# A change to a kernel

A Trainium2 kernel in Tile for eight cores. Each change is traced through the code before it is run; then its result is given, and at the end why.

## The inputs

From the reference program:

~~~python
D_MODEL = 1024
BATCH = 1
SEQ = 1024
DEPTH = 1
D_MIX = D_MODEL
HY_WIDTH = D_MIX // 4
LRU_WIDTH = D_MIX // 4
MLA_HEADS = 8
MLA_V_DIM = (D_MIX - HY_WIDTH - LRU_WIDTH) // MLA_HEADS
MLA_NOPE_DIM = MLA_V_DIM
MLA_ROPE_DIM = MLA_V_DIM // 2
MLA_KV_LORA = 4 * MLA_V_DIM
MLA_Q_LORA = 12 * MLA_V_DIM
ROPE_THETA = 10000.0
Q_BLOCK = 128
HY_ORDER = 2
HY_SHORT_CONV = 3
HY_POS_EMB = 33
HY_FILTER_FFN = 64
HY_FAST_DECAY = 0.3
HY_SLOW_DECAY = 1.5
HY_DECAY_TARGET = 1e-2
LRU_BLOCKS = 4
LRU_BLOCK_WIDTH = LRU_WIDTH // LRU_BLOCKS
LRU_CONV = 4
LRU_C = 8.0
N_EXPERTS = 16
EC_CAPACITY_FACTOR = 2
EXPERT_FF = D_MODEL
EPS = 1e-5
IN_SIZES = [(HY_ORDER + 1) * HY_WIDTH, LRU_WIDTH, LRU_WIDTH, MLA_Q_LORA, MLA_KV_LORA, MLA_ROPE_DIM]
N_IN = sum(IN_SIZES)
IN_SPLITS = [int(v) for v in np.cumsum(IN_SIZES)[:-1]]
kernel_name = "hybrid_hyena_rglru_mla_ecmoe_encoder"
F32 = jnp.float32
~~~

The reference program's inputs, by name, type and shape, before any split over the cores:

~~~text
x: bfloat16 [1, 1024, 1024]
ln_in_g: bfloat16 [1024]
ln_in_b: bfloat16 [1024]
w_in: bfloat16 [1, 1024, 2336]
hy_conv_w: bfloat16 [1, 3, 768]
hy_conv_b: bfloat16 [1, 768]
hy_ffn_w1: bfloat16 [1, 33, 64]
hy_ffn_b1: bfloat16 [1, 64]
hy_sin_f1: bfloat16 [1, 64]
hy_ffn_w2: bfloat16 [1, 64, 64]
hy_ffn_b2: bfloat16 [1, 64]
hy_sin_f2: bfloat16 [1, 64]
hy_ffn_w3: bfloat16 [1, 64, 1024]
hy_skip: bfloat16 [1, 2, 256]
lru_conv_w: bfloat16 [1, 4, 256]
lru_conv_b: bfloat16 [1, 256]
lru_wa: bfloat16 [1, 2, 4, 64, 64]
lru_ba: bfloat16 [1, 2, 256]
lru_wx: bfloat16 [1, 2, 4, 64, 64]
lru_bx: bfloat16 [1, 2, 256]
lru_lambda: bfloat16 [1, 2, 256]
mla_q_norm_g: bfloat16 [1, 768]
mla_w_uq: bfloat16 [1, 768, 768]
mla_kv_norm_g: bfloat16 [1, 256]
mla_w_ukv: bfloat16 [1, 256, 1024]
group_norm_g: bfloat16 [1, 1024]
w_out: bfloat16 [1, 1024, 1024]
ln_mix_g: bfloat16 [1, 1024]
ln_mix_b: bfloat16 [1, 1024]
router_w: bfloat16 [1, 1024, 16]
exp_w_gate: bfloat16 [1, 16, 1024, 1024]
exp_w_up: bfloat16 [1, 16, 1024, 1024]
exp_w_down: bfloat16 [1, 16, 1024, 1024]
ln_ffn_g: bfloat16 [1, 1024]
ln_ffn_b: bfloat16 [1, 1024]
~~~

## The kernel

This version passes the check below. Parts that the changes do not touch are left out, as marked.

~~~python
import numpy as np
import ml_dtypes
from concourse import bass, mybir
NC8 = ("core_a", "core_b", "hbm")
PAIR = ("core_a", "core_b")
GRP = [list(range(8))]
DT = mybir.dt
BF, FH, F32, I32 = DT.bfloat16, DT.float16, DT.float32, DT.int32
OP = mybir.AluOpType
ACT = mybir.ActivationFunctionType
ALPHA = 2.0 ** 0.25
EPS = 1e-5
def input_shard_spec():
    return {
        "x": (None, NC8, None),
        "exp_w_gate": (None, NC8, None, None),
        "exp_w_up": (None, NC8, None, None),
        "exp_w_down": (None, NC8, None, None),
        "hy_skip": (None, None, NC8),
        "lru_ba": (None, None, NC8),
        "lru_bx": (None, None, NC8),
        "lru_lambda": (None, None, NC8),
# ... lines 23 to 27 left out
def _tables():
# ... lines 29 to 31 left out
    th = np.pi / 1024 * np.outer(n + 0.5, n + 0.5)
# ... lines 33 to 61 left out
    freqs = np.linspace(1e-4, 15, 16, dtype=f4)[None, :]
    ang = (2.0 * np.pi * ti * freqs / 1024).astype(f4)
    z = np.concatenate([t, np.cos(ang), -np.sin(ang)], axis=-1).astype(f4)
    zh = z.astype(bf)
# ... lines 66 to 75 left out
    pc = np.zeros((8, 128, 320), f4)
    pb = np.zeros((8, 64, 96), f4)
    for c in range(8):
        w_ = win[:, 32 * c:32 * c + 32]
        w_ = np.concatenate([w_[idx], w_[1023 - idx]], axis=0)
        pc[c, :, 0:256] = w_.reshape(8, 128, 32).transpose(1, 0, 2).reshape(128, 256)
        tk = slice(128 * c, 128 * c + 128)
        pc[c, :, 256:288] = np.concatenate([co[tk], co[tk]], -1)
        pc[c, :, 288:320] = np.concatenate([-si[tk], si[tk]], -1)
        o = 32 * (c % 2)
        pb[c, :, 0:64] = np.eye(64)
        pb[c, o:o + 32, 64:96] = np.eye(32)
    return qt, fc, bc.astype(hf), zs, pc, pb.astype(hf)
def kernel(tc, ins, outs, dbg=None):
    nc = tc.nc
    V, S, G, T, D = nc.vector, nc.scalar, nc.gpsimd, nc.tensor, nc.sync
# ... lines 92 to 94 left out
    def dump(name, ap):
        if dbg is not None:
            dbg(name, ap)
    def after(inst, dep, sync=True):
        tc.add_manual_dep(inst.ins, dep.ins.name, mybir.DependencyInfo(
            mybir.DependencyClass.Sync if sync else mybir.DependencyClass.NoSync, mybir.DependencyReason.DATA),
            reason="pace")
        return inst
# ... lines 103 to 105 left out
    blk = nc.s_assert_within(pid // 2, 0, 3)
    def mm(out, lhsT, rhs, start=True, stop=True):
        return T.matmul(out, lhsT=lhsT, rhs=rhs, start=start, stop=stop)
    cp = tc.sbuf_pool(name="const", bufs=1)
    cp_ = cp.__enter__()
    wp = tc.sbuf_pool(name="expw", bufs=1)
    wp_ = wp.__enter__()
    def ct(shape, dt, name, pool=None):
        return (pool or cp_).tile(shape, dt, name=name)
# ... lines 115 to 117 left out
    def big():
        cnt[0] += 1
        return pp.tile([128, 1024], F32, name="big%d" % cnt[0], tag="big", bufs=2)
    def sml():
        cnt[0] += 1
        return pp.tile([128, 512], F32, name="sml%d" % cnt[0], tag="sml", bufs=4)
    fc = ct([128, 512], F32, "fc")
    bc = ct([128, 144], FH, "bc")
    pc = ct([128, 320], F32, "pc")
    idf, iota, um = fc[:, 0:128], fc[:, 128:256], fc[:, 256:384]
    cst, ebase = fc[:, 416:448].rearrange("p (k g) -> p k g", g=8), fc[:, 402:410]
    idb, mskq, mskg = bc[:, 0:128], bc[:, 128:130], bc[:, 130:133]
    epsT = ct([128, 8], F32, "epsT")
    V.memset(epsT[:], -0.5)
    ones_b = ct([128, 1], FH, "ones_b")
    V.memset(ones_b[:], 1.0)
    x1 = ct([128, 1024], F32, "x1")
    Wg = [ct([128, 8, 1024], BF, "Wg%d" % e, wp_) for e in range(2)]
    al_cm = tc.sbuf_pool(name="al", bufs=1, side="right", reuse_waits="tile")
    al = al_cm.__enter__()
    pl_cm = tc.sbuf_pool(name="pl", bufs=1, side="right", reuse_waits="tile")
    pl = pl_cm.__enter__()
    pa_cm = tc.sbuf_pool(name="pa", bufs=1, side="right", reuse_waits="tile")
    pa = pa_cm.__enter__()
    P_ = lambda shape, dt, name, tag=None: pl.tile(shape, dt, name=name, **(dict(tag=tag) if tag else {}))
    A = lambda shape, dt, name, tag=None: pa.tile(shape, dt, name=name, **(dict(tag=tag) if tag else {}))
    L = lambda shape, dt, name, tag=None: al.tile(shape, dt, name=name, **(dict(tag=tag) if tag else {}))
    def s4(shape, dt, name):
        return pa.tile(shape, dt, name=name, tag="s4", bufs=2)
    def s2(shape, dt, name):
        return pa.tile(shape, dt, name=name, tag="s2", bufs=5)
    xt = A([128, 1024], BF, "xt")
    D.dma_start(out=xt[:], in_=ins["x"][0])
    vt = A([48, 128], BF, "vt")
    V.memset(vt[:], 0.0)
    S.dma_start(out=bc[:], in_=bc_d[:, :])
    S.dma_start(out=vt[0:8, :], in_=ins["ln_in_g"][:].rearrange("(a p) -> a p", p=128))
    S.dma_start(out=vt[8:16, :], in_=ins["ln_in_b"][:].rearrange("(a p) -> a p", p=128))
    lmb = A([128, 1], BF, "lmb")
    for h in range(2):
        G.dma_start(out=lmb[64 * h:64 * h + 64, :], in_=ins["lru_lambda"][0].rearrange("d (c o) -> (d c) o", o=1))
    zs = s4([33, 2, 1024], BF, "zs")
    D.dma_start(out=zs[:], in_=zs_d[:, :, :])
    w1t = A([33, 64], BF, "w1t")
    D.dma_start(out=w1t[:], in_=ins["hy_ffn_w1"][0])
    vf = A([4, 128], BF, "vf")
    for i, k in enumerate(["hy_ffn_b1", "hy_sin_f1", "hy_ffn_b2", "hy_sin_f2"]):
        G.dma_start(out=vf[i:i + 1, :].rearrange("o (a b) -> o a b", a=2),
                    in_=ins[k][0:1, None, :].broadcast_to([1, 2, 64]))
    w2b = A([64, 64], BF, "w2b")
    D.dma_start(out=w2b[:], in_=ins["hy_ffn_w2"][0])
    wsel = A([128, 8, 352], BF, "wsel")
    wiv = ins["w_in"][0].rearrange("(c p) n -> p c n", p=128)
    D.dma_start(out=wsel[:, :, 192:320], in_=wiv[:, :, bass.ds(pid * 128 + 1280, 128)])
    w3t = A([64, 4, 32], BF, "w3t")
    w3v = ins["hy_ffn_w3"][0].rearrange("j (g n) -> j g n", n=256)
    D.dma_start(out=w3t[:], in_=w3v[:, :, bass.ds(pid * 32, 32)])
    D.dma_start(out=pc[:], in_=pc_d[bass.ds(pid, 1)].rearrange("o p f -> (o p) f"))
    D.dma_start(out=wsel[:, :, 96:160], in_=wiv[:, :, bass.ds(blk * 64 + 768, 64)])
    D.dma_start(out=wsel[:, :, 160:192], in_=wiv[:, :, bass.ds(pid * 32 + 1024, 32)])
    D.dma_start(out=fc[:], in_=fc_d[:, :])
    D.dma_start(out=wsel[:, :, 320:352], in_=wiv[:, :, 2304:2336])
    for g in range(3):
        D.dma_start(out=wsel[:, :, 32 * g:32 * g + 32], in_=wiv[:, :, bass.ds(pid * 32 + 256 * g, 32)])
    qt = P_([128, 2, 4, 512], FH, "qt")
    ORD = [[slice(None), slice(None, None, -1)], [slice(None, None, -1), slice(None)]]
# ... lines 184 to 186 left out
    def stats(src, name, pool):
        st = pool.tile([128, 2, 6], F32, name=name + "st")
        for h in range(2):
            V.bn_stats(out=st[:, h, :], in_=src[:, 512 * h:512 * h + 512])
        mv = pool.tile([128, 2], F32, name=name + "mv")
        V.bn_aggr(out=mv[:], in_=st[:])
        rs = pool.tile([128, 1], F32, name=name + "rs")
        V.tensor_scalar_add(rs[:], mv[:, 1:2], EPS)
        G.tensor_tensor(out=rs[:], in0=rs[:], in1=epsT[:, 0:1], op=OP.pow)
        return mv, rs
    def columns(src, n, name):
        ps = sml()
        mm(ps[:, 0:n], src[0:n, :], idb[0:n, 0:n])
        out = ct([128, n], F32, name)
        V.tensor_copy(out[:], ps[:, 0:n])
        return out
    sp = A([128, 8], F32, "sp")
# ... lines 204 to 206 left out
    V.tensor_scalar(out=sp[:, 0:1], in0=lam, scalar1=-1.0, scalar2=0.0, op0=OP.mult, op1=OP.max)
    V.tensor_scalar_mul(sp[:, 1:2], lam, -1.0)
    V.tensor_tensor(out=sp[:, 1:2], in0=sp[:, 1:2], in1=lam, op=OP.min)
    G.tensor_tensor(out=sp[:, 1:2], in0=sp[:, 7:8], in1=sp[:, 1:2], op=OP.pow)
    S.activation(out=sp[:, 1:2], in_=sp[:, 1:2], func=ACT.Ln, bias=1.0)
    V.tensor_tensor(out=sp[:, 0:1], in0=sp[:, 0:1], in1=sp[:, 1:2], op=OP.add)
    V.tensor_scalar_mul(sp[:, 2:3], sp[:, 0:1], 4.0)
    V.tensor_scalar_mul(sp[:, 3:4], sp[:, 0:1], -4.0)
    S.activation(out=sp[:, 1:2], in_=sp[:, 7:8], func=ACT.Sin)
    mv, rs = stats(xt, "l0", pa)
    vc = columns(vt, 16, "vc")
    xn = A([128, 1024], FH, "xn")
# ... lines 219 to 231 left out
    def bcast(out, src, pat, gates=()):
        kw = dict(repeat=pat) if " S " not in pat.split("->")[0] else dict(rearrange=pat)
        with tc.collective(replica_groups=GRP, shared_outs=[out], sems=1) as cc:
            inc = cc.remote_dma_broadcast_einops(out, src, remote_sem=cc.sems[0], **kw)
            trig = [i for i in nc.cur_bb.bb.instructions if "RemoteDMABroadcast" in type(i).__name__ or "RemoteDMABroadcast" in str(i)[:120]][-1]
            for g in gates:
                m_ = G.memset(g, 0.0)
                tc.add_manual_dep(m_.ins, trig.name, mybir.DependencyInfo(
                    mybir.DependencyClass.NoSync, mybir.DependencyReason.DATA), reason="after the send")
            cc.wait_inc(cc.sems[0], inc, acquire=[out])
# ... lines 242 to 244 left out
    D.dma_start(out=wuq, in_=ins["mla_w_uq"][0].rearrange("(r p) n -> p r n", p=128))
    D.dma_start(out=wuk, in_=ins["mla_w_ukv"][0].rearrange("(r p) n -> p r n", p=128))
    vu = A([48, 128], BF, "vu")
    G.memset(vu[:], 0.0)
    G.dma_start(out=vu[8:14, :], in_=ins["mla_q_norm_g"][0].rearrange("(r a) -> r a", a=128))
    G.dma_start(out=vu[14:16, :], in_=ins["mla_kv_norm_g"][0].rearrange("(r a) -> r a", a=128))
    for i, k in enumerate(["lru_ba", "lru_bx"]):
        G.dma_start(out=vu[16 + i:17 + i, :].rearrange("o (h d c) -> o h d c", h=2, d=2),
                    in_=ins[k][:, None, :, :].broadcast_to([1, 2, 2, 32]))
    hw = ins["hy_conv_w"][0].rearrange("j (g n) -> j g n", n=256)
    D.dma_start(out=vu[0:3, 0:96].rearrange("j (g n) -> j g n", g=3), in_=hw[:, :, bass.ds(pid * 32, 32)])
    G.dma_start(out=vu[3:7, 0:64], in_=ins["lru_conv_w"][0])
    G.dma_start(out=vu[7:8, 0:64], in_=ins["lru_conv_b"][0:1, :])
    Dj = [P_([97, 96], BF, "Dj%d" % j) for j in range(3)]
    D.dma_start(out=Dj[1][96:97, :].rearrange("o (g n) -> o g n", g=3),
                in_=ins["hy_conv_b"][0:1].rearrange("o (g n) -> o g n", n=256)[:, :, bass.ds(pid * 32, 32)])
    pbt = A([64, 96], FH, "pbt")
    D.dma_start(out=pbt[:], in_=pb_d[bass.ds(pid, 1)].rearrange("o p f -> (o p) f"))
    wgt = A([64, 128], BF, "wgt")
    for i, k in enumerate(["lru_wa", "lru_wx"]):
        D.dma_start(out=wgt[:, 64 * i:64 * i + 64].rearrange("p (a b) -> p a b", a=2),
                    in_=ins[k][0, :, 0].rearrange("d j k -> j d k")[:, :, bass.ds(par * 32, 32)])
    skb = P_([128, 64], BF, "skb")
    G.dma_start(out=skb[:], in_=ins["hy_skip"][0].rearrange("o c -> (o c)")[None, :].broadcast_to([128, 64]))
# ... lines 269 to 272 left out
    G.dma_start(out=gsb[0:1, :, 0:32], in_=gn[0:1, 0:256].rearrange("o (r a) -> o r a", a=32))
    G.dma_start(out=gsb[1:2, :, 32:64], in_=gn[0:1, 256:512].rearrange("o (r a) -> o r a", a=32))
    G.dma_start(out=gsb[2:3, :, 64:128], in_=gn[0:1, 512:1024].rearrange("o (r a) -> o r a", a=64))
# ... lines 276 to 278 left out
    TWO_PI = float(2 * np.pi)
    MAGIC = float(1.5 * 2 ** 23)
    vfc = columns(vf, 4, "vfc")
    def sin_layer(ps, bcol, fcol, name, h):
        fs = pa.tile([128, 2], F32, name=name + "fs")
        V.tensor_scalar_mul(fs[:, 0:1], vfc[:, fcol:fcol + 1], 1.0 / TWO_PI)
        V.tensor_tensor(out=fs[:, 1:2], in0=fs[:, 0:1], in1=vfc[:, bcol:bcol + 1], op=OP.mult)
        uk = s4([128, 2, 512], F32, name + "uk")
        u, k = uk[:, 0, :], uk[:, 1, :]
        V.tensor_scalar(out=u, in0=ps, scalar1=fs[:, 0:1], scalar2=fs[:, 1:2], op0=OP.mult, op1=OP.add)
        V.tensor_scalar(out=k, in0=u, scalar1=MAGIC, scalar2=MAGIC, op0=OP.add, op1=OP.subtract)
        V.tensor_tensor(out=u, in0=u, in1=k, op=OP.subtract)
        S.activation(out=h[:], in_=u, func=ACT.Sin, scale=TWO_PI * (1 - 1e-6))
        return h
# ... lines 293 to 313 left out
    FR = P_([128, 2, 4, 128], F32, "FR")
    FG = P_([128, 4, 2, 128], FH, "FG")
    for h in range(2):
        ps = sml()
# ... lines 318 to 322 left out
        wv = pc[:, 128 * h:128 * h + 128].rearrange("p (t c) -> p t c", c=32)
        V.tensor_tensor(out=FR[:, h].rearrange("p t (g c) -> p t g c", c=32),
                        in0=ps[:].rearrange("p (t g c) -> p t g c", t=4, c=32),
                        in1=wv[:, :, None, :].broadcast_to([128, 4, 4, 32]), op=OP.mult)
    G.tensor_tensor(out=FG[:, :, 0, :], in0=FR[:, 0], in1=FR[:, 1], op=OP.add)
    G.tensor_tensor(out=FG[:, 0:2, 1, :], in0=FR[:, 0, 0:2], in1=FR[:, 1, 0:2], op=OP.subtract)
    G.tensor_tensor(out=FG[:, 2:4, 1, :], in0=FR[:, 1, 2:4], in1=FR[:, 0, 2:4], op=OP.subtract)
# ... lines 330 to 332 left out
    V.tensor_tensor(out=hb0s[:], in0=hb0[:, 0:64], in1=skb[:], op=OP.subtract)
    V.tensor_scalar_mul(hb0s[:], hb0s[:], -1.0 / 32)
    vcu = columns(vu, 19, "vcu")
# ... lines 336 to 341 left out
    def project(c0, n, h):
        ps = sml()
        for c in range(8):
            mm(ps[0:n, :].rearrange("p (r t) -> p r t", r=4), wsel[:, c, c0:c0 + n],
               xTa[:, 4 * h:4 * h + 4, c, :], c == 0, c == 7)
        return ps
    cqT = A([128, 1024], FH, "cqT")
    for h in range(2):
        ps = project(192, 128, h)
# ... lines 351 to 353 left out
    D.dma_start(out=qt[:].rearrange("p a b c -> p (a b c)"), in_=qt_d[:, :])
# ... lines 355 to 360 left out
    xg = A([32, 1024], FH, "xg")
    for h in range(2):
        ps = project(96, 96, h)
# ... lines 364 to 369 left out
    def project_hy(p_, o_, h):
        ps = project(0, 96, h)
        e_ = 511 * (1 - h)
        S.copy(p_[0:96, 1:513], (ps[0:96, ::-1] if h else ps[0:96, :]))
        S.copy(o_[0:96, 513:514], ps[0:96, e_:e_ + 1])
# ... lines 375 to 379 left out
    V.tensor_tensor(out=kr[:, 1, :], in0=kr[:, 0, :], in1=cc_, op=OP.mult)
    V.tensor_tensor(out=kr[:, 2, :].rearrange("p (a b) -> p a b", a=2),
                    in0=kr[:, 0, :].rearrange("p (a b) -> p a b", a=2)[:, ::-1, :],
                    in1=ss_.rearrange("p (a b) -> p a b", a=2), op=OP.mult)
    V.tensor_tensor(out=pay[:, :, 160:192], in0=kr[:, 1:2, :].broadcast_to([128, 8, 32]),
                    in1=kr[:, 2:3, :].broadcast_to([128, 8, 32]), op=OP.add)
# ... lines 386 to 389 left out
    S.activation(out=csq[:], in_=cqR[:], func=ACT.Square)
# ... lines 391 to 395 left out
    V.tensor_tensor(out=rr[:], in0=prs[:, 0:2], in1=fc[:, 400:402], op=OP.add)
# ... lines 397 to 408 left out
    qa = A([128, 2, 8, 32], FH, "qa")
    S.activation(out=qs[:], in_=qn, func=ACT.Copy, scale=rr[:, 0:1])
    V.tensor_scalar_mul(pay[:].rearrange("p h (g w) -> p h g w", w=96)[:, :, 1:3, 0:64],
                        pkv[:].rearrange("p (h g d) -> p h g d", g=2, d=64), rr[:, 1:2])
    qsi = G.tensor_copy(pay[:, :, 0:64], qs[:, :, 0:64])
    V.tensor_tensor(out=qa[:, 0].rearrange("p h (a b) -> p h a b", a=2),
                    in0=qs[:, :, 64:96].rearrange("p h (a b) -> p h a b", a=2)[:, :, ::-1, :],
                    in1=ss_.rearrange("p (a b) -> p a b", a=2)[:, None].broadcast_to([128, 8, 2, 16]), op=OP.mult)
    V.tensor_tensor(out=qa[:, 1], in0=qs[:, :, 64:96], in1=cc_[:, None, :].broadcast_to([128, 8, 32]), op=OP.mult)
    V.tensor_tensor(out=pay[:, :, 64:96], in0=qa[:, 0], in1=qa[:, 1], op=OP.add)
    qkv = L([128, 8, 264], FH, "qkv", "qkv")
    wo = L([128, 8, 1024], BF, "wo", "w16")
    G.memset(qkv[:, :, 256:257], 1.0)
    bcast(qkv[:, :, 0:256], pay[:, :, 0:256], A2A, gates=[Wg[0][0:1, 0, 0:1], Wg[0][0:1, 1, 0:1], Wg[0][0:1, 2, 0:1], wo[0:1, 0, 0:1], wo[32:33, 0, 0:1], wo[64:65, 0, 0:1]])
    yT = L([128, 1024], FH, "yT")
    xc = A([64, 1024], FH, "xc")
    for h in range(2):
        ps = sml()
        for j in range(4):
            mm(ps[0:64, :], Lj[:, j, :], p_lr[:, j + 512 * h:j + 512 * h + 512], j == 0, j == 3)
        S.activation(out=xc[:, 512 * h:512 * h + 512], in_=ps[0:64, :], func=ACT.Identity, bias=vcu[0:64, 7:8])
    xcr = xc[:, ::-1]
    pga, pgx, pxf = sml(), sml(), sml()
    for h in range(2):
        for d in range(2):
            m_ = (xcr if d else xc)[:, 512 * h:512 * h + 512]
            q_ = slice(64 * h + 32 * d, 64 * h + 32 * d + 32)
            mm(pga[q_, :], wgt[:, 32 * d:32 * d + 32], m_)
            mm(pgx[q_, :], wgt[:, 64 + 32 * d:96 + 32 * d], m_)
            mm(pxf[q_, :], pbt[:, 64:96], m_)
    th = s2([128, 512], F32, "th")
    thx = s2([128, 512], F32, "thx")
    S.activation(out=th[:], in_=pga[:], func=ACT.Tanh, scale=0.5, bias=sp[:, 4:5])
    S.activation(out=thx[:], in_=pgx[:], func=ACT.Tanh, scale=0.5, bias=sp[:, 5:6])
    V.scalar_tensor_tensor(out=thx[:], in0=thx[:], scalar=1.0, in1=pxf[:], op0=OP.add, op1=OP.mult)
    aa = s2([128, 512], F32, "aa")
    S.activation(out=aa[:], in_=th[:], func=ACT.Exp, scale=sp[:, 3:4], bias=sp[:, 3:4])
    S.activation(out=th[:], in_=th[:], func=ACT.Tanh, scale=sp[:, 2:3], bias=sp[:, 2:3])
    ww = s2([128, 512], F32, "ww")
    S.activation(out=ww[:], in_=aa[:], func=ACT.Square)
    V.scalar_tensor_tensor(out=ww[:], in0=ww[:], scalar=1.0, in1=th[:], op0=OP.add, op1=OP.mult)
    ge = s4([32, 1024], F32, "ge")
    after(G.tensor_tensor(out=ge[:], in0=xg[:], in1=xg[:], op=OP.mult), qsi, False)
    G.tensor_scalar(out=ge[:], in0=ge[:], scalar1=0.044715, scalar2=1.0, op0=OP.mult, op1=OP.add)
    G.tensor_tensor(out=ge[:], in0=ge[:], in1=xg[:], op=OP.mult)
    S.activation(out=ge[:], in_=ge[:], func=ACT.Tanh, scale=float(np.sqrt(2 / np.pi)))
    G.tensor_scalar(out=ge[:], in0=ge[:], scalar1=0.5, scalar2=0.5, op0=OP.mult, op1=OP.add)
    G.tensor_tensor(out=ge[:], in0=ge[:], in1=xg[:], op=OP.mult)
    S.activation(out=ww[:], in_=ww[:], func=ACT.Sqrt, scale=0.25)
    V.tensor_tensor(out=ww[:], in0=ww[:], in1=thx[:], op=OP.mult)
    hs = s2([128, 512], F32, "hs")
    ini = A([128, 1], F32, "ini")
    V.tensor_tensor_scan(out=hs[0:64, :], data0=aa[0:64, :], data1=ww[0:64, :], initial=0.0, op0=OP.mult, op1=OP.add)
    V.tensor_copy(ini[64:128, :], hs[0:64, 511:512])
    V.tensor_tensor_scan(out=hs[64:128, :], data0=aa[64:128, :], data1=ww[64:128, :], initial=ini[64:128, :],
                         op0=OP.mult, op1=OP.add)
    def lru_out():
        hsh = s2([128, 512], FH, "hsh")
        V.tensor_copy(hsh[:], hs[:])
        ply = (sml(), sml())
        for h in range(2):
            o_ = ply[h][0:32, :]
            mm(o_, idb[:, 64 * h:64 * h + 32], hsh[:], True, False)
            mm(o_, idb[:, 96 - 64 * h:128 - 64 * h], hsh[:, ::-1], False, True)
            V.tensor_tensor(out=yT[32:64, 512 * h:512 * h + 512], in0=o_, in1=ge[:, 512 * h:512 * h + 512], op=OP.mult)
    gb0 = s4([128, 2, 1024], BF, "gb0")
    for i, k in enumerate(["ln_in_g", "ln_in_b"]):
        D.dma_start(out=gb0[:, i, :], in_=ins[k][:][None, :].broadcast_to([128, 1024]))
    after(G.tensor_tensor(out=x1[:], in0=xn[:], in1=gb0[:, 0, :], op=OP.mult), qsi, False)
    G.tensor_tensor(out=x1[:], in0=x1[:], in1=gb0[:, 1, :], op=OP.add)
    qT = L([100, 1024], FH, "qT", "qT")
    kT = L([100, 1024], FH, "kT", "kT")
    m8 = L([128, 8], FH, "m8")
    yat = L([128, 8, 64], FH, "yat")
    PT = L([128, 8, 1024], FH, "PT", "t16")
    G.memset(kT[96:100, :], -1.0)
    def attention():
        for dst, off in ((qT, 0), (kT, 96)):
            pt = sml()
            ptb = pt[:].bitcast(FH)
            for r in range(8):
                T.transpose(ptb[0:96, 128 * r:128 * r + 128], qkv[:, r, off:off + 96], idb)
            (V.tensor_copy if off else S.copy)(dst[0:96, :], ptb[0:96, :])
            yield
        def scores(qb):
            ps = big()
            for h in range(2):
                mm(ps[:, 512 * h:512 * h + 512], qT[0:96, 128 * qb:128 * qb + 128], kT[0:96, 512 * h:512 * h + 512])
            V.reduce_max(out=m8[:, qb:qb + 1], in_=ps[:], axis=mybir.AxisListType.X)
        def maxima(h):
            pm = sml()
            pmb = pm[:].bitcast(FH)
            T.transpose(pmb[0:4, 0:128], m8[:, 4 * h:4 * h + 4], idb)
            V.tensor_tensor(out=qT[96:100, 512 * h:512 * h + 512].rearrange("p (a b) -> p a b", a=4),
                            in0=pmb[0:4, None, 0:128].broadcast_to([4, 4, 128]), in1=bdmv, op=OP.mult)
        def probs(h, kb):
            ps = sml()
            mm(ps[:], kT[:, 128 * kb:128 * kb + 128], qT[:, 512 * h:512 * h + 512])
            S.activation(out=PT[:, kb, 512 * h:512 * h + 512], in_=ps[:], func=ACT.Exp)
        def values(h, q, po):
            qb = 4 * h + q
            for kb in range(8):
                mm(po[:, 128 * q:128 * q + 65], PT[:, kb, 128 * qb:128 * qb + 128], qkv[:, kb, 192:257], kb == 0, kb == 7)
        def out(h, po):
            pov = po[:].rearrange("p (q d) -> p q d", d=128)
            ri = L([128, 4], F32, "ri%d" % h)
            V.reciprocal(ri[:], pov[:, :, 64])
            V.tensor_tensor(out=yat[:, 4 * h:4 * h + 4, :], in0=pov[:, :, 0:64],
                            in1=ri[:, :, None].broadcast_to([128, 4, 64]), op=OP.mult)
        def trans(h):
            pt = sml()
            ptb = pt[:].bitcast(FH)
            for q in range(4):
                T.transpose(ptb[0:64, 128 * q:128 * q + 128], yat[:, 4 * h + q, :], idb)
            S.copy(yT[64:128, 512 * h:512 * h + 512], ptb[0:64, 0:512])
        for qb in range(4):
            scores(qb)
            yield
        scores(4)
        yield
        maxima(0)
        yield
        for i in range(4):
            probs(0, 2 * i)
            yield
            probs(0, 2 * i + 1)
            if i < 3:
                scores(5 + i)
            yield
        maxima(1)
        yield
        po = sml()
        for i in range(4):
            probs(1, 2 * i)
            probs(1, 2 * i + 1)
            yield
            values(0, i, po)
            yield
        out(0, po)
        yield
        po = sml()
        for i in range(4):
            values(1, i, po)
        out(1, po)
        trans(0)
        yield
        trans(1)
        yield
    KA = P_([128, 2, 4, 2, 64], F32, "KA")
    KB = P_([128, 2, 4, 2, 64], F32, "KB")
    spt = P_([128, 4, 8, 64], F32, "spt")
    def spectra():
        for kb in range(4):
            ps = sml()
            for a in range(2):
                for b in range(4):
                    mm(ps[:, 256 * a:256 * a + 256].rearrange("p (s g) -> p s g", s=2), qt[:, a, b, 128 * kb:128 * kb + 128],
                       FG[:, b, ORD[a][kb // 2], :], b == 0, b == 3)
                if a:
                    V.tensor_tensor(out=spt[:, kb], in0=ps[:].rearrange("p (g c) -> p g c", g=8),
                                    in1=cst[:, kb, :, None].broadcast_to([128, 8, 64]), op=OP.mult)
                yield
        sv = spt[:].rearrange("p k (a s g) (o c) -> p k a s g o c", a=2, s=2, o=2)
        kv = lambda K, o, a: K[:, o, :, a, :].rearrange("p k (s c) -> p k s c", s=2)
        for o in range(2):
            G.tensor_tensor(out=kv(KA, o, 1), in0=sv[:, :, 0, :, 1, o, :], in1=sv[:, :, 1, :, 1, o, :], op=OP.add)
            G.tensor_copy(KB[:, o, :, 0, :], KA[:, o, :, 1, :])
            G.tensor_tensor(out=kv(KA, o, 0), in0=sv[:, :, 0, :, 0, o, :], in1=sv[:, :, 1, :, 0, o, :], op=OP.add)
            G.tensor_tensor(out=kv(KA, o, 0), in0=kv(KA, o, 0),
                            in1=hb0s[:, None, None, 32 * o:32 * o + 32].broadcast_to([128, 4, 2, 32]), op=OP.add)
            G.tensor_copy(KB[:, o, :, 1, :], KA[:, o, :, 0, :])
    kk = lambda j: 97 if j == 1 else 96
    hg = P_([128, 2, 4, 64], F32, "hg")
    yh = P_([128, 2, 4, 32], FH, "yh")
    def hyena():
        zs_ = P_([128, 2, 4, 32], F32, "zs0")
        zz = P_([128, 4, 2, 32], FH, "zz")
        for sl in range(2):
            pz = sml()
            pzv = pz[:].rearrange("p (t c) -> p t c", c=128)
            for b in range(4):
                c0 = 256 * (b % 2)
                for j in (1, 0, 2):
                    fwd = (b < 2) == (sl == 0)
                    a0 = c0 + j + sl if fwd else c0 + 3 - sl - j
                    mm(pzv[:, b, 0:96], (p_hy if fwd else p_hr)[0:kk(j), a0:a0 + 255:2], Dj[j][0:kk(j), :], j == 1, j == 2)
            V.tensor_copy(zs_[:, sl], pzv[:, :, 64:96])
            V.tensor_scalar_mul(hg[:, sl], pzv[:, :, 0:64], 1.0 / 64)
            yield
        V.tensor_tensor(out=zz[:, :, 0, :], in0=zs_[:, 0], in1=zs_[:, 1], op=OP.add)
        V.tensor_tensor(out=zz[:, :, 1, :], in0=zs_[:, 0], in1=zs_[:, 1], op=OP.subtract)
        yield
        for o in range(2):
            ab = sml()
            abv = ab[:].rearrange("p (k a c) -> p k a c", k=4, a=2)
            for kb in range(4):
                for a in range(2):
                    for b in range(4):
                        mm(abv[:, kb, a].rearrange("p (s c) -> p s c", s=2), qt[:, a, b, 128 * kb:128 * kb + 128],
                           zz[:, b, ORD[a][kb // 2], :], b == 0, b == 3)
                if kb % 2:
                    yield "gap" if kb == 3 else None
            tt = P_([128, 2, 4, 2, 64], F32, "tt%d" % o, "tt")
            V.tensor_tensor(out=tt[:, 0], in0=abv, in1=KA[:, o], op=OP.mult)
            V.tensor_tensor(out=tt[:, 1], in0=abv, in1=KB[:, o], op=OP.mult)
            Y = P_([128, 4, 2, 2, 32], FH, "Y%d" % o, "Y")
            yv = Y[:].rearrange("p k a s c -> p k a (s c)")
            V.tensor_tensor(out=yv[:, :, 0], in0=tt[:, 0, :, 0], in1=tt[:, 0, :, 1], op=OP.add)
            V.tensor_tensor(out=yv[:, :, 1], in0=tt[:, 1, :, 1], in1=tt[:, 1, :, 0], op=OP.subtract)
            yield "gap"
            py = sml()
            P = py[:, 0:256].rearrange("p (t s c) -> p t s c", s=2, c=32)
            for b in range(4):
                for a in range(2):
                    for kb in range(4):
                        mm(P[:, b], qt[:, a, kb, 128 * b:128 * b + 128], Y[:, kb, a, ORD[a][kb // 2], :],
                           kb == 0 and a == 0, kb == 3 and a == 1)
                if b == 1:
                    yield
            pys = P_([128, 4, 32], F32, "pys%d" % o, "pys")
            V.tensor_copy(pys[:], P[:, :, 1])
            zo_ = P_([128, 2, 4, 32], F32, "zo_%d" % o, "zo_")
            V.tensor_tensor(out=zo_[:, 0], in0=P[:, :, 0], in1=pys[:], op=OP.add)
            V.tensor_tensor(out=zo_[:, 1], in0=P[:, :, 0], in1=pys[:], op=OP.subtract)
            V.tensor_tensor(out=(yh if o else zo_)[:], in0=zo_[:], in1=hg[:, :, :, 32 * o:32 * o + 32], op=OP.mult)
            if o == 0:
                zz = P_([128, 4, 2, 32], FH, "zz1")
                V.tensor_tensor(out=zz[:, :, 0, :], in0=zo_[:, 0], in1=zo_[:, 1], op=OP.add)
                V.tensor_tensor(out=zz[:, :, 1, :], in0=zo_[:, 0], in1=zo_[:, 1], op=OP.subtract)
            yield "gap"
        pt = sml()
        ptb = pt[:].bitcast(FH)
        for sl in range(2):
            for b in range(4):
                T.transpose(ptb[0:32, 512 * sl + 128 * b:512 * sl + 128 * b + 128], yh[:, sl, b, :], idb)
        yr = yT[0:32, ::-1]
        V.tensor_copy(yT[0:32, 0:511:2], ptb[0:32, 0:256])
        V.tensor_copy(yr[:, 1:512:2], ptb[0:32, 256:512])
        V.tensor_copy(yr[:, 0:511:2], ptb[0:32, 512:768])
        V.tensor_copy(yT[0:32, 1:512:2], ptb[0:32, 768:1024])
        yield
    def step(g, n=1):
        r = None
        for _ in range(n):
            r = next(g, "end")
            if r is not None:
                break
        return r
    with tc.manual_schedule(engines={mybir.EngineType.PE}):
        att, spec, hy = attention(), spectra(), hyena()
        step(hy, 3)
        step(spec, 5)
        step(att, 2)
        for i in range(6):
            step(att, 1)
            step(spec, 1)
        while step(spec, 1) != "end":
            pass
        lru_out()
        r = None
        while True:
            a_ = step(att, 2 if r == "gap" else 1)
            r = step(hy, 2) if r != "end" else r
            if a_ == "end" and r == "end":
                break
    dump("yT", yT[:])
    pa_cm.__exit__(None, None, None)
    wov = ins["w_out"][0]
    D.dma_start(out=wo[0:32], in_=wov[0:256].rearrange("(r p) n -> p r n", p=32))
    D.dma_start(out=wo[32:64], in_=wov[256:512].rearrange("(r p) n -> p r n", p=32))
    D.dma_start(out=wo[64:128], in_=wov[512:1024].rearrange("(r p) n -> p r n", p=64))
    bl_cm = tc.sbuf_pool(name="bl", bufs=1, reuse_waits="tile")
    bl = bl_cm.__enter__()
    Wu = [ct([128, 8, 1024], BF, "Wu%d" % e, bl) for e in range(2)]
    gbc = ct([128, 4, 1024], BF, "gbc", bl)
    rwb = ct([128, 8, 16], BF, "rwb", bl)
    chain = []
    def load_w(Ws, ks):
        for W, k in zip(Ws, ks):
            for e in range(2):
                wv = ins[k][0, e].rearrange("(c p) f -> p c f", p=128)
                for q in range(8):
                    i_ = D.dma_start(out=W[e][:, q:q + 1, :], in_=wv[:, q:q + 1, :])
                    if len(chain) >= 3:
                        after(i_, chain[-3])
                    chain.append(i_)
    D.dma_start(out=rwb[:], in_=ins["router_w"][0].rearrange("(c p) e -> p c e", p=128))
    load_w((Wg,), ("exp_w_gate",))
    for i, k in enumerate(["ln_mix_g", "ln_mix_b", "ln_ffn_g", "ln_ffn_b"]):
        D.dma_start(out=gbc[:, i, :], in_=ins[k][0:1, :].broadcast_to([128, 1024]))
    load_w((Wu,), ("exp_w_up",))
    pl_cm.__exit__(None, None, None)
    bl2_cm = tc.sbuf_pool(name="bl2", bufs=1, reuse_waits="tile")
    bl2 = bl2_cm.__enter__()
    Wd = [ct([128, 8, 1024], BF, "Wd%d" % e, bl2) for e in range(2)]
    x2h = ct([128, 1024], FH, "x2h", bl2)
    load_w((Wd,), ("exp_w_down",))
    yR = L([128, 8, 128], FH, "yR", "qT")
    bcast(yR[:], yT[:].rearrange("p (s t) -> p s t", s=8), A2A)
    ysq = L([128, 8, 128], BF, "ysq", "kT")
    zb = L([128, 1024], F32, "zb", "qkv")
    st1 = L([128, 2, 6], F32, "st1")
    yn = L([128, 8, 128], FH, "yn")
    with tc.manual_schedule(engines={mybir.EngineType.PE}):
        warm2 = sml()
        def warm(n):
            for i in range(n):
                mm(warm2[:], idb, yT[:, 512 * (i % 2):512 * (i % 2) + 512])
        warm(6)
        V.tensor_tensor(out=ysq[:], in0=yR[:], in1=yR[:], op=OP.mult)
# ... lines 719 to 724 left out
        G.tensor_tensor(out=g3[:], in0=g3[:], in1=epsT[:, 0:3], op=OP.pow)
# ... lines 726 to 744 left out
    def finish_stats(st, pool, name):
        mv = pool.tile([128, 2], F32, name=name + "mv")
        V.bn_aggr(out=mv[:], in_=st[:])
        rs = pool.tile([128, 1], F32, name=name + "rs")
        V.tensor_scalar_add(rs[:], mv[:, 1:2], EPS)
        G.tensor_tensor(out=rs[:], in0=rs[:], in1=epsT[:, 0:1], op=OP.pow)
        return mv, rs
# ... lines 752 to 759 left out
    al_cm.__exit__(None, None, None)
    pb_cm = tc.sbuf_pool(name="pb", bufs=1, side="right", reuse_waits="tile")
    pb = pb_cm.__enter__()
    B = lambda shape, dt, name, tag=None: pb.tile(shape, dt, name=name, **(dict(tag=tag) if tag else {}))
# ... lines 764 to 844 left out
    def dispatch(e):
        for q in range(2):
            ps = sml()
            for i in range(4):
                d = 4 * q + i
                for tb in range(8):
                    mm(ps[:, 128 * i:128 * i + 128], x2a[:, tb, 128 * d:128 * d + 128], Sg[e][:, tb, :], tb == 0, tb == 7)
            (S.copy if q else V.tensor_copy)(xe[:, e, 4 * q:4 * q + 4, :].rearrange("p a b -> p (a b)"), ps[:])
    gcol = B([128, 2], F32, "gcol")
    ST = [B([128, 1024], FH, "ST%d" % e) for e in range(2)]
    def unsort(e):
        pgc = sml()
        for tb in range(8):
            mm(pgc[:, 0:2], Sg[e][:, tb, :], ahl[:, e, tb, :], tb == 0, tb == 7)
        V.reduce_sum(out=gcol[:, e:e + 1], in_=pgc[:, 0:2], axis=mybir.AxisListType.X)
        pst = sml()
        pstb = pst[:].bitcast(FH)
        for tb in range(8):
            T.transpose(pstb[:, 128 * tb:128 * tb + 128], Sg[e][:, tb, :], idb)
        V.tensor_copy(ST[e][:], pstb[:])
    hd = [B([128, 1024], FH, "hd%d" % e) for e in range(2)]
    ye = [B([128, 1024], FH, "ye%d" % e) for e in range(2)]
    def gate_up(e):
        pgt_, pup = big(), big()
        for W, ps in ((Wg[e], pgt_), (Wu[e], pup)):
            for f in range(8):
                for d in range(8):
                    mm(ps[:, 128 * f:128 * f + 128], W[:, d, 128 * f:128 * f + 128], xe[:, e, d, :], d == 0, d == 7)
        for h in range(2):
            cs = slice(512 * h, 512 * h + 512)
            S.activation(out=hd[e][:, cs], in_=pgt_[:, cs], func=ACT.Silu)
            V.tensor_tensor(out=hd[e][:, cs], in0=hd[e][:, cs], in1=pup[:, cs], op=OP.mult)
    def down(e, h):
        cs = slice(512 * h, 512 * h + 512)
        pdn = sml()
        for f in range(8):
            mm(pdn[:], hd[e][:, 128 * f:128 * f + 128], Wd[e][:, f, cs], f == 0, f == 7)
        S.activation(out=ye[e][:, cs], in_=pdn[:], func=ACT.Copy, scale=gcol[:, e:e + 1])
# ... lines 883 to 931 left out
~~~

## The check

Each version is built for the chip and then run in the instruction-level simulator with its race detector on. The run must end, and the outputs must be finite and agree with the reference within bounds. A version can fail by a data race, a semaphore race, a deadlock, NaN or inf, wrong values, a read of memory that it has not written, or a refusal by the build. The simulator fills memory that was never written with NaN and refuses most reads of bytes that still belong to an earlier tile. Tile gives a tile its slot at its first write; tiles of one tag take their slots in the order in which the code first writes them, while other ready work may be reordered; a deadlock over slots is found when the kernel is built.

## Change 1, to the kernel above

~~~diff
--- before.py
+++ after.py
@@ -84,7 +84,7 @@
         pc[c, :, 288:320] = np.concatenate([-si[tk], si[tk]], -1)
         o = 32 * (c % 2)
         pb[c, :, 0:64] = np.eye(64)
-        pb[c, o:o + 32, 64:96] = np.eye(32)
+        pb[c, o:o + 32, 64:96] = 0.5 * np.eye(32)
     return qt, fc, bc.astype(hf), zs, pc, pb.astype(hf)
 def kernel(tc, ins, outs, dbg=None):
     nc = tc.nc
@@ -426,45 +426,49 @@
         ps = sml()
         for j in range(4):
             mm(ps[0:64, :], Lj[:, j, :], p_lr[:, j + 512 * h:j + 512 * h + 512], j == 0, j == 3)
-        S.activation(out=xc[:, 512 * h:512 * h + 512], in_=ps[0:64, :], func=ACT.Identity, bias=vcu[0:64, 7:8])
+        V.tensor_scalar_add(xc[:, 512 * h:512 * h + 512], ps[0:64, :], vcu[0:64, 7:8])
     xcr = xc[:, ::-1]
-    pga, pgx, pxf = sml(), sml(), sml()
-    for h in range(2):
-        for d in range(2):
-            m_ = (xcr if d else xc)[:, 512 * h:512 * h + 512]
-            q_ = slice(64 * h + 32 * d, 64 * h + 32 * d + 32)
-            mm(pga[q_, :], wgt[:, 32 * d:32 * d + 32], m_)
-            mm(pgx[q_, :], wgt[:, 64 + 32 * d:96 + 32 * d], m_)
-            mm(pxf[q_, :], pbt[:, 64:96], m_)
     th = s2([128, 512], F32, "th")
     thx = s2([128, 512], F32, "thx")
-    S.activation(out=th[:], in_=pga[:], func=ACT.Tanh, scale=0.5, bias=sp[:, 4:5])
-    S.activation(out=thx[:], in_=pgx[:], func=ACT.Tanh, scale=0.5, bias=sp[:, 5:6])
-    V.scalar_tensor_tensor(out=thx[:], in0=thx[:], scalar=1.0, in1=pxf[:], op0=OP.add, op1=OP.mult)
     aa = s2([128, 512], F32, "aa")
-    S.activation(out=aa[:], in_=th[:], func=ACT.Exp, scale=sp[:, 3:4], bias=sp[:, 3:4])
-    S.activation(out=th[:], in_=th[:], func=ACT.Tanh, scale=sp[:, 2:3], bias=sp[:, 2:3])
     ww = s2([128, 512], F32, "ww")
-    S.activation(out=ww[:], in_=aa[:], func=ACT.Square)
-    V.scalar_tensor_tensor(out=ww[:], in0=ww[:], scalar=1.0, in1=th[:], op0=OP.add, op1=OP.mult)
     ge = s4([32, 1024], F32, "ge")
     after(G.tensor_tensor(out=ge[:], in0=xg[:], in1=xg[:], op=OP.mult), qsi, False)
     G.tensor_scalar(out=ge[:], in0=ge[:], scalar1=0.044715, scalar2=1.0, op0=OP.mult, op1=OP.add)
     G.tensor_tensor(out=ge[:], in0=ge[:], in1=xg[:], op=OP.mult)
-    S.activation(out=ge[:], in_=ge[:], func=ACT.Tanh, scale=float(np.sqrt(2 / np.pi)))
-    G.tensor_scalar(out=ge[:], in0=ge[:], scalar1=0.5, scalar2=0.5, op0=OP.mult, op1=OP.add)
-    G.tensor_tensor(out=ge[:], in0=ge[:], in1=xg[:], op=OP.mult)
-    S.activation(out=ww[:], in_=ww[:], func=ACT.Sqrt, scale=0.25)
-    V.tensor_tensor(out=ww[:], in0=ww[:], in1=thx[:], op=OP.mult)
+    def lru_gates():
+        pga, pgx, pxf = sml(), sml(), sml()
+        for h in range(2):
+            for d in range(2):
+                m_ = (xcr if d else xc)[:, 512 * h:512 * h + 512]
+                q_ = slice(64 * h + 32 * d, 64 * h + 32 * d + 32)
+                mm(pga[q_, :], wgt[:, 32 * d:32 * d + 32], m_)
+                mm(pgx[q_, :], wgt[:, 64 + 32 * d:96 + 32 * d], m_)
+                mm(pxf[q_, :], pbt[:, 64:96], m_)
+        S.activation(out=th[:], in_=pga[:], func=ACT.Tanh, scale=0.5, bias=sp[:, 4:5])
+        S.activation(out=thx[:], in_=pgx[:], func=ACT.Tanh, scale=0.5, bias=sp[:, 5:6])
+        V.scalar_tensor_tensor(out=thx[:], in0=thx[:], scalar=1.0, in1=pxf[:], op0=OP.add, op1=OP.mult)
+        S.activation(out=aa[:], in_=th[:], func=ACT.Exp, scale=sp[:, 3:4], bias=sp[:, 3:4])
+        S.activation(out=th[:], in_=th[:], func=ACT.Tanh, scale=sp[:, 2:3], bias=sp[:, 2:3])
+        S.activation(out=ww[:], in_=aa[:], func=ACT.Square)
+        S.activation(out=ge[:], in_=ge[:], func=ACT.Tanh, scale=float(np.sqrt(2 / np.pi)))
+    def lru_gelu():
+        G.tensor_tensor(out=ww[:], in0=ww[:], in1=thx[:], op=OP.mult)
+        G.tensor_scalar(out=ge[:], in0=ge[:], scalar1=0.5, scalar2=0.5, op0=OP.mult, op1=OP.add)
+        G.tensor_tensor(out=ge[:], in0=ge[:], in1=xg[:], op=OP.mult)
     hs = s2([128, 512], F32, "hs")
     ini = A([128, 1], F32, "ini")
-    V.tensor_tensor_scan(out=hs[0:64, :], data0=aa[0:64, :], data1=ww[0:64, :], initial=0.0, op0=OP.mult, op1=OP.add)
-    V.tensor_copy(ini[64:128, :], hs[0:64, 511:512])
-    V.tensor_tensor_scan(out=hs[64:128, :], data0=aa[64:128, :], data1=ww[64:128, :], initial=ini[64:128, :],
-                         op0=OP.mult, op1=OP.add)
+    def lru_sqrt():
+        V.scalar_tensor_tensor(out=ww[:], in0=ww[:], scalar=1.0, in1=th[:], op0=OP.add, op1=OP.mult)
+        S.activation(out=ww[:], in_=ww[:], func=ACT.Sqrt)
+    def lru_scan():
+        V.tensor_tensor_scan(out=hs[0:64, :], data0=aa[0:64, :], data1=ww[0:64, :], initial=0.0, op0=OP.mult, op1=OP.add)
+        V.tensor_copy(ini[64:128, :], hs[0:64, 511:512])
+        V.tensor_tensor_scan(out=hs[64:128, :], data0=aa[64:128, :], data1=ww[64:128, :], initial=ini[64:128, :],
+                             op0=OP.mult, op1=OP.add)
     def lru_out():
         hsh = s2([128, 512], FH, "hsh")
-        V.tensor_copy(hsh[:], hs[:])
+        S.copy(hsh[:], hs[:])
         ply = (sml(), sml())
         for h in range(2):
             o_ = ply[h][0:32, :]
@@ -474,8 +478,6 @@
     gb0 = s4([128, 2, 1024], BF, "gb0")
     for i, k in enumerate(["ln_in_g", "ln_in_b"]):
         D.dma_start(out=gb0[:, i, :], in_=ins[k][:][None, :].broadcast_to([128, 1024]))
-    after(G.tensor_tensor(out=x1[:], in0=xn[:], in1=gb0[:, 0, :], op=OP.mult), qsi, False)
-    G.tensor_tensor(out=x1[:], in0=x1[:], in1=gb0[:, 1, :], op=OP.add)
     qT = L([100, 1024], FH, "qT", "qT")
     kT = L([100, 1024], FH, "kT", "kT")
     m8 = L([128, 8], FH, "m8")
@@ -524,16 +526,12 @@
         for qb in range(4):
             scores(qb)
             yield
-        scores(4)
-        yield
         maxima(0)
         yield
         for i in range(4):
             probs(0, 2 * i)
-            yield
             probs(0, 2 * i + 1)
-            if i < 3:
-                scores(5 + i)
+            scores(4 + i)
             yield
         maxima(1)
         yield
@@ -592,8 +590,8 @@
                     fwd = (b < 2) == (sl == 0)
                     a0 = c0 + j + sl if fwd else c0 + 3 - sl - j
                     mm(pzv[:, b, 0:96], (p_hy if fwd else p_hr)[0:kk(j), a0:a0 + 255:2], Dj[j][0:kk(j), :], j == 1, j == 2)
-            V.tensor_copy(zs_[:, sl], pzv[:, :, 64:96])
-            V.tensor_scalar_mul(hg[:, sl], pzv[:, :, 0:64], 1.0 / 64)
+            S.copy(zs_[:, sl], pzv[:, :, 64:96])
+            S.mul(hg[:, sl], pzv[:, :, 0:64], 1.0 / 64)
             yield
         V.tensor_tensor(out=zz[:, :, 0, :], in0=zs_[:, 0], in1=zs_[:, 1], op=OP.add)
         V.tensor_tensor(out=zz[:, :, 1, :], in0=zs_[:, 0], in1=zs_[:, 1], op=OP.subtract)
@@ -626,7 +624,7 @@
                 if b == 1:
                     yield
             pys = P_([128, 4, 32], F32, "pys%d" % o, "pys")
-            V.tensor_copy(pys[:], P[:, :, 1])
+            S.copy(pys[:], P[:, :, 1])
             zo_ = P_([128, 2, 4, 32], F32, "zo_%d" % o, "zo_")
             V.tensor_tensor(out=zo_[:, 0], in0=P[:, :, 0], in1=pys[:], op=OP.add)
             V.tensor_tensor(out=zo_[:, 1], in0=P[:, :, 0], in1=pys[:], op=OP.subtract)
@@ -642,8 +640,8 @@
             for b in range(4):
                 T.transpose(ptb[0:32, 512 * sl + 128 * b:512 * sl + 128 * b + 128], yh[:, sl, b, :], idb)
         yr = yT[0:32, ::-1]
-        V.tensor_copy(yT[0:32, 0:511:2], ptb[0:32, 0:256])
-        V.tensor_copy(yr[:, 1:512:2], ptb[0:32, 256:512])
+        S.copy(yT[0:32, 0:511:2], ptb[0:32, 0:256])
+        S.copy(yr[:, 1:512:2], ptb[0:32, 256:512])
         V.tensor_copy(yr[:, 0:511:2], ptb[0:32, 512:768])
         V.tensor_copy(yT[0:32, 1:512:2], ptb[0:32, 768:1024])
         yield
@@ -654,23 +652,39 @@
             if r is not None:
                 break
         return r
-    with tc.manual_schedule(engines={mybir.EngineType.PE}):
+    ET = mybir.EngineType
+    with tc.manual_schedule(engines={ET.PE, ET.DVE, ET.Activation, ET.Pool}):
         att, spec, hy = attention(), spectra(), hyena()
+        step(att, 3)
         step(hy, 3)
-        step(spec, 5)
+        step(att, 1)
+        lru_gates()
+        step(spec, 2)
+        step(att, 1)
+        step(spec, 2)
+        lru_sqrt()
+        step(att, 1)
+        step(spec, 4)
+        lru_gelu()
+        step(spec, 1)
+        step(att, 3)
+        step(hy, 2)
+        step(att, 1)
+        lru_scan()
         step(att, 2)
-        for i in range(6):
-            step(att, 1)
-            step(spec, 1)
-        while step(spec, 1) != "end":
-            pass
+        step(hy, 1)
+        step(att, 4)
+        step(hy, 2)
         lru_out()
-        r = None
-        while True:
-            a_ = step(att, 2 if r == "gap" else 1)
-            r = step(hy, 2) if r != "end" else r
-            if a_ == "end" and r == "end":
-                break
+        step(att, 2)
+        step(hy, 3)
+        step(att, 3)
+        step(hy, 2)
+        step(att, 1)
+        step(hy, 2)
+        step(att, 9)
+        G.tensor_tensor(out=x1[:], in0=xn[:], in1=gb0[:, 0, :], op=OP.mult)
+        G.tensor_tensor(out=x1[:], in0=x1[:], in1=gb0[:, 1, :], op=OP.add)
     dump("yT", yT[:])
     pa_cm.__exit__(None, None, None)
     wov = ins["w_out"][0]
~~~

### Trace

1. Hunks in order.
- `_tables`: `pb[...,64:96]` becomes half an identity, so `pbt[:, 64:96]` changes.
- `xc`: the bias add moves from Scalar to Vector (PSUM in, fp16 SBUF out).
- LRU: the gate work splits into `lru_gates`, `lru_gelu`, `lru_sqrt`, `lru_scan`; tags `s2`, `s4`, `sml`. The `ww*thx` product moves to Pool, and `scale=0.25` leaves the Sqrt.
- `lru_out`: the `hsh` copy moves to Scalar.
- `x1`: two Pool ops move to the end of the scheduled block.
- `attention`: `scores(4)` moves into the probs loop, and some yields disappear.
- `hyena`: evacuations of `pz`, `P` and half of the final `ptb` move to Scalar.
- Schedule: four engines are now manual, and the drain loops are replaced by a fixed list of `step` calls.

2. Is the factor of one half preserved? Before: `Sqrt(0.25*w) * (1+tanh)*pxf`, that is 0.5·sqrt(w)·(1+tanh)·x. After: `Sqrt(w)` times `(1+tanh)*pxf` with `pxf` = 0.5·x. 0.5 is exact in fp16. The gates `pga` and `pgx` use `wgt`, not `pbt[:, 64:96]`, so they are unchanged. The value is the same.

3. Legality of new operands. `V.tensor_scalar_add(xc, ps[0:64], vcu[0:64, 7:8])` has one PSUM tensor and a `[64,1]` fp32 scalar; `vcu` is an F32 tile. `G.tensor_tensor` on `ww`, `thx` touches SBUF only, which matters because the Trainium skill's PSUM page bars GpSimd from PSUM. `hyena`'s new `S.copy` and `S.mul` read PSUM and write SBUF. All are within the engines' reach.

4. Order of the LRU pieces. The calls come as gates, sqrt, gelu, scan, out. `lru_gates` writes `th`, `thx`, `aa`, `ww` (Square) and applies Tanh to `ge`. `lru_sqrt` does `(ww+1)*th`, then Sqrt. `lru_gelu` multiplies `ww` by `thx` and finishes `ge`. `lru_scan` reads `aa`, `ww`. `lru_out` reads `hs`, `ge`. Every read follows its writer in program order.
Tag `s2` has 5 slots: `th, thx, aa, ww, hs`, with `hsh` sixth. `hsh` waits for the slot of `th`, whose last reader is in `lru_sqrt`, well before. It closes there.

5. Attention counted by yields: 2 for the transposes, scores 0–3 (3–6), `maxima(0)` (7), four probs steps (8–11), `maxima(1)` (12), eight probs/values steps (13–20), `out(0)` (21), values/out/`trans(0)` (22), `trans(1)` (23).
`maxima(0)` needs `m8[:,0:4]`, from scores 0–3. `maxima(1)` needs `m8[:,4:8]`, from `scores(4 + i)`, i = 0..3, at 8–11. Both are satisfied.
The `step(att, n)` counts are 3,1,1,1,3,1,2,4,2,3,1 = 22, then 9, which runs 23 and meets "end". Attention contains no "gap", so nothing is cut short; it finishes.

6. Spectra: two yields per `kb`, 8 in all, then the Pool combination up to the end. The calls are 2,2,4,1 = 9; the ninth runs the `KA`/`KB` code. This precedes `hy` step 6, which reads `KA` and `KB`. It finishes too.

7. PSUM slots (`sml`, 4 bufs) under manual order. `lru_gates` writes three tiles when `pz` of both slots has been evacuated by Scalar and no spectra tile is open. `spec` is always stepped in even amounts until done, so its `ps` is not left half filled. `ab` stays open from hy 4–5 to hy 6, alongside probs tiles and `pm`: at most one held plus transients. `po` is written first at attention 14 and released by `out(0)` at 21; between them come `py`, then `ply` (two), then `ab` plus probs tiles. Held tiles never exceed three while another is asked for, and the readers of the transients are earlier in their own engine order. No cycle appears. `big` has 2 slots and each scores tile is released by its own `reduce_max`, so it behaves likewise.

8. Does hyena run to its end? Its yields, with values:
1, 2 (the two `sl`, None), 3 (`zz`, None);
o = 0: 4 (kb=1, None), 5 (kb=3, "gap"), 6 ("gap" after `Y`), 7 (b==1, None), 8 ("gap");
o = 1: 9 (None), 10 ("gap"), 11 ("gap"), 12 (None), 13 ("gap");
then the transposes of `yh` and the four copies into `yT[0:32]`, and yield 14.
`step` is unchanged: `if r is not None: break`. A "gap" therefore ends the call even with trips left.

9. The calls `step(hy, n)` in order are 3, 2, 1, 2, 3, 2, 2.
- 3: yields 1, 2, 3, all None.
- 2: 4, then 5 "gap".
- 1: 6.
- 2: 7, then 8 "gap".
- 3: 9 None, then 10 "gap", break; the third trip is lost.
- 2: 11 "gap" on the first trip, break; the second is lost.
- 2: 12 None, 13 "gap", break.
The requested total is 15, enough for 14 yields and the end, but two trips are lost, so 13 yields are consumed. The old loop kept calling until `r == "end"`; no such loop remains, and no later `step(hy, ...)` is printed.

10. What is missing then? After yield 13 come `T.transpose(ptb[0:32, ...], yh[:, sl, b, :], idb)` and the writes
`S.copy(yT[0:32, 0:511:2], ...)`, `S.copy(yr[:, 1:512:2], ...)` and the two `V.tensor_copy` lines. None is ever issued. Could another line write those partitions? `lru_out` writes `yT[32:64]`, and `trans` writes `yT[64:128]`. No printed line writes `yT[0:32]` elsewhere, and `yT` has its own name in pool `al`, with no memset printed. Partitions 0–31 of all 1024 columns stay unwritten.

11. Who reads them? `bcast(yR[:], yT[:].rearrange("p (s t) -> p s t", s=8), A2A)` sends all 128 partitions, and `warm` does `mm(warm2[:], idb, yT[:, 512 * (i % 2):...])` with 128 partitions of moving data. Both come right after the block and neither is conditional. The reads touch bytes that no instruction wrote, which the simulator holds as NaN. `yR` then feeds `ysq`, so if the read were let through, NaN would spread from there.

12. Remaining places. `x1` is now formed from `xn` and `gb0` before `pa_cm.__exit__`, so both tiles still live; x1's own pool is `const`. The `after(..., qsi, False)` removed there was only a pacing edge (NoSync). `ge` keeps its edge and is written on Pool before the block. No further fault shows.

13. Weighing: the lost last stage of hyena follows from generator counts alone, so it holds on every schedule. No build-time slot cycle was found to come before it. The expected failure is a read of never-written `yT[0:32]` by the send or the warm matmuls; the alternative reporting of the same fault would be NaN on the way.

Verdict before the run: it reads memory that it has not written, or goes out of bounds (chance of passing: 3 in 100).

### Result

The version read memory that it had not written, or went out of bounds.

~~~text
concourse.bass_interp.WorkerFailure: Worker process crashed during simulation: 1 (exit code 1), 2 (exit code 1), 3 (exit code 1), 4 (exit code 1), 5 (exit code 1), 6 (exit code 1), 7 (exit code 1), 8 (exit code 1)
Worker 1 raised RuntimeError: Attempt to read data for sbuf tensor yT_505 (id: 71) accessed memory that's partially uninitialized
(The other workers' errors are in this exception's `raised`, and on stderr.)
~~~

## Trying a fix

Steps 8 to 11 found this: `yT_505` (id: 71) is `yT`, "partially uninitialized" because partitions 0-31 lack hyena's yield-14 copies; all eight workers stop with exit code 1. A repair can drain `hy` before the block ends, after `yh` is written; `att` and `spec` already finish.

~~~diff
--- before.py
+++ after.py
@@ -684,4 +684,6 @@
         step(hy, 2)
         step(att, 9)
+        while step(hy, 1) != "end":
+            pass
         G.tensor_tensor(out=x1[:], in0=xn[:], in1=gb0[:, 0, :], op=OP.mult)
         G.tensor_tensor(out=x1[:], in0=x1[:], in1=gb0[:, 1, :], op=OP.add)
~~~

The loop consumes yield 14 and then the end, so the eight transposes and four copies are issued before the send and the warm matmuls. They need one `sml` slot, and by then `po`, `ab` and `py` have their last readers behind them. The remaining risk is a fault that the early stop hid: wrong values, or the Scalar and Vector writes interleaved in `yT[0:32]`. Their elements are disjoint, so success is likely. Chance of passing: 88 in 100.

The patched version passed the check.

The run confirms that draining `hy` after `step(att, 9)` brings the missing copies back, and that the check finds no second fault behind the first; the patched version was not run on a chip. The patch cures the fault and keeps every other hunk of the change. The last Hyena stage now follows all of attention in the manual order, so it gives up any interleaving with `trans(1)`. Draining it before `step(att, 9)` is another place the code allows.

## Why change 1 failed

The rule comes from the code. Each trip of the loop in `step` ends with `if r is not None: break`, so a `yield "gap"` cancels the remaining trips of its call, and a sum of requested trips bounds the yields consumed only from above. Before the change the loop that ran until `r == "end"` made up for every cancelled trip. On a chip the result would be wrong as well (not run): the code sends 32 partitions of leftover bytes as the Hyena output.

The trace in hindsight. The deciding steps 8 and 9 hold, and step 10 ties the lost trips to the missing writes. The recount of attention (23 yields; 22 trips, then 9) and of spectra (8 yields, 9 trips) holds. The result confirms that a read of `yT` came first, leaving open which of step 11's two readers it was. Step 7's PSUM count and step 4's slot count for `s2` could not see other users in the left-out lines. The failing version was built and reached the simulator, so no slot cycle was found in it, and the patched version, with the last stage added, passed too.

To carry over. When a drain loop over generators is replaced by fixed step counts, replay each call against every yielded value that ends a call early, and check that the last stage, with its writes, is still reached.
